# A change to a kernel

A Trainium2 kernel in Tile. Each change is traced through the code before it is run; then its result is given, and at the end why.

## The reference

~~~python
import math
import jax, jax.numpy as jnp
from jax import lax
import numpy as np
D_MODEL = 1024
BATCH = 1
SEQ = 512
DEPTH = 2
HEAD_DIM = 64
A_GROUPS = ((128, 1), (512, 4), (2048, 16))
A_HEADS_PER_GROUP = 4
A_HEADS = A_HEADS_PER_GROUP * len(A_GROUPS)
A_WIDTH = A_HEADS * HEAD_DIM
B_HEADS = D_MODEL // HEAD_DIM
B_WIDTH = B_HEADS * HEAD_DIM
N_A = DEPTH // 2
N_B = DEPTH - N_A
D_FF = 2816
CONV_W = 3
ROPE_DIM = HEAD_DIM // 4
ROPE_THETA = 500000.0
BLK = 128
EPS = 1e-6
NEG = -1e30
kernel_name = "yoco_dilated_fox_convffn_trunk"
def rms_norm(x, g):
    x32 = x.astype(jnp.float32)
    y = x32 * lax.rsqrt(jnp.mean(x32 * x32, axis=-1, keepdims=True) + EPS)
    return (y * g.astype(jnp.float32)).astype(x.dtype)
def rope_tables(T):
    pos = jnp.arange(T, dtype=jnp.float32)
    inv = ROPE_THETA ** (-jnp.arange(0, ROPE_DIM, 2, dtype=jnp.float32) / ROPE_DIM)
    ang = pos[:, None] * inv[None, :]
    return jnp.cos(ang), jnp.sin(ang)
def apply_rope(t, cos, sin):
    half = ROPE_DIM // 2
    c = cos[None, :, None, :].astype(t.dtype)
    s = sin[None, :, None, :].astype(t.dtype)
    x1 = t[..., :half]
    x2 = t[..., half:ROPE_DIM]
    return jnp.concatenate([x1 * c - x2 * s, x2 * c + x1 * s, t[..., ROPE_DIM:]], axis=-1)
def banded_attention(q, k, v, n_back):
    N, L, H, D = q.shape
    nb = L // BLK
    qb = q.reshape(N, nb, BLK, H, D)
    kb = k.reshape(N, nb, BLK, H, D)
    vb = v.reshape(N, nb, BLK, H, D)
    def with_prev(t):
        prev = jnp.pad(t[:, :-1], ((0, 0), (1, 0), (0, 0), (0, 0), (0, 0)))
        return jnp.concatenate([prev, t], axis=2)
    kc, vc = with_prev(kb), with_prev(vb)
    s = jnp.einsum('nbqhd,nbkhd->nbhqk', qb, kc).astype(jnp.float32) * (D ** -0.5)
    rel = (jnp.arange(BLK)[:, None] + BLK) - jnp.arange(2 * BLK)[None, :]
    band = (rel >= 0) & (rel <= n_back)
    has_prev = (jnp.arange(nb)[:, None, None] > 0) | (jnp.arange(2 * BLK)[None, None, :] >= BLK)
    mask = band[None] & has_prev
    s = jnp.where(mask[None, :, None], s, NEG)
    m = jnp.max(s, axis=-1, keepdims=True)
    p = jnp.exp(s - m)
    l = jnp.sum(p, axis=-1, keepdims=True)
    o = jnp.einsum('nbhqk,nbkhd->nbqhd', (p / l).astype(v.dtype), vc)
    lse = (m + jnp.log(l))[..., 0]
    return o.reshape(N, L, H, D), lse.transpose(0, 1, 3, 2).reshape(N, L, H)
def dilated_mixer(xn, w_qkv, w_o, cos, sin):
    B, T, _ = xn.shape
    qkv = xn @ w_qkv
    q, k, v = jnp.split(qkv, 3, axis=-1)
    q = apply_rope(q.reshape(B, T, A_HEADS, HEAD_DIM), cos, sin)
    k = apply_rope(k.reshape(B, T, A_HEADS, HEAD_DIM), cos, sin)
    v = v.reshape(B, T, A_HEADS, HEAD_DIM)
    G = A_HEADS_PER_GROUP
    outs, lses = [], []
    for g, (window, r) in enumerate(A_GROUPS):
        L = T // r
        Lp = -(-L // BLK) * BLK
        def gather(t):
            t = t[:, :, g * G:(g + 1) * G].reshape(B, L, r, G, HEAD_DIM)
            t = t.transpose(0, 2, 1, 3, 4).reshape(B * r, L, G, HEAD_DIM)
            return jnp.pad(t, ((0, 0), (0, Lp - L), (0, 0), (0, 0)))
        o, lse = banded_attention(gather(q), gather(k), gather(v), window // r)
        o = o[:, :L].reshape(B, r, L, G, HEAD_DIM).transpose(0, 2, 1, 3, 4).reshape(B, T, G, HEAD_DIM)
        lse = lse[:, :L].reshape(B, r, L, G).transpose(0, 2, 1, 3).reshape(B, T, G)
        outs.append(o)
        lses.append(lse)
    alpha = jax.nn.softmax(jnp.stack(lses, axis=0), axis=0)
    o = jnp.concatenate([outs[g] * alpha[g][..., None].astype(outs[g].dtype)
                         for g in range(len(A_GROUPS))], axis=2)
    return o.reshape(B, T, A_WIDTH) @ w_o
def fox_mixer(xn, w_q, w_o, k, v, c):
    B, T, _ = xn.shape
    q = (xn @ w_q).reshape(B, T, B_HEADS, HEAD_DIM)
    c_t = c.transpose(0, 2, 1)
    scale = HEAD_DIM ** -0.5
    outs = []
    for i in range(T // BLK):
        q0, q1 = i * BLK, (i + 1) * BLK
        s = jnp.einsum('bqhd,bkhd->bhqk', q[:, q0:q1], k[:, :q1]).astype(jnp.float32) * scale
        s = s + (c_t[:, :, q0:q1, None] - c_t[:, :, None, :q1])
        causal = jnp.arange(q0, q1)[:, None] >= jnp.arange(q1)[None, :]
        s = jnp.where(causal, s, NEG)
        p = jax.nn.softmax(s, axis=-1).astype(v.dtype)
        outs.append(jnp.einsum('bhqk,bkhd->bqhd', p, v[:, :q1]))
    o = jnp.concatenate(outs, axis=1)
    return o.reshape(B, T, B_WIDTH) @ w_o
def conv_ffn(xn, w_up, cw, cb, w_down):
    a = xn @ w_up
    T = a.shape[1]
    ap = jnp.pad(a, ((0, 0), (CONV_W - 1, 0), (0, 0)))
    a = sum(ap[:, j:j + T] * cw[j] for j in range(CONV_W)) + cb
    gate, val = jnp.split(a, 2, axis=-1)
    return (jax.nn.gelu(gate, approximate=True) * val) @ w_down
def setup_inputs(seed: int = 0) -> dict:
    key = jax.random.key(seed)
    ks = jax.random.split(key, 14)
    def nrm(k, shape, fan_in):
        return jax.random.normal(k, shape, jnp.float32) * fan_in ** -0.5
    return {
        "x": jax.random.normal(ks[0], (BATCH, SEQ, D_MODEL), jnp.float32),
        "norm_gains": 1.0 + 0.05 * jax.random.normal(ks[1], (DEPTH, 4, D_MODEL), jnp.float32),
        "w_qkv_a": nrm(ks[2], (N_A, D_MODEL, 3 * A_WIDTH), D_MODEL),
        "w_o_a": nrm(ks[3], (N_A, A_WIDTH, D_MODEL), A_WIDTH),
        "w_q_b": nrm(ks[4], (N_B, D_MODEL, B_WIDTH), D_MODEL),
        "w_o_b": nrm(ks[5], (N_B, B_WIDTH, D_MODEL), B_WIDTH),
        "kv_norm": 1.0 + 0.05 * jax.random.normal(ks[6], (D_MODEL,), jnp.float32),
        "w_kvf": nrm(ks[7], (D_MODEL, 2 * B_WIDTH + B_HEADS), D_MODEL),
        "b_f": 3.0 + 0.5 * jax.random.normal(ks[8], (B_HEADS,), jnp.float32),
        "w_up": nrm(ks[9], (DEPTH, D_MODEL, 2 * D_FF), D_MODEL),
        "conv_w": nrm(ks[10], (DEPTH, CONV_W, 2 * D_FF), CONV_W),
        "conv_b": 0.01 * jax.random.normal(ks[11], (DEPTH, 2 * D_FF), jnp.float32),
        "w_down": nrm(ks[12], (DEPTH, D_FF, D_MODEL), D_FF),
    }
def reference(x, norm_gains, w_qkv_a, w_o_a, w_q_b, w_o_b, kv_norm, w_kvf, b_f,
              w_up, conv_w, conv_b, w_down):
    B, T, _ = x.shape
    cos, sin = rope_tables(T)
    h = x
    k_sh = v_sh = c_sh = None
    for l in range(DEPTH):
        g = norm_gains[l]
        if l < N_A:
            mix = dilated_mixer(rms_norm(h, g[0]), w_qkv_a[l], w_o_a[l], cos, sin)
        else:
            if l == N_A:
                kvf = rms_norm(h, kv_norm) @ w_kvf
                k_sh = kvf[..., :B_WIDTH].reshape(B, T, B_HEADS, HEAD_DIM)
                v_sh = kvf[..., B_WIDTH:2 * B_WIDTH].reshape(B, T, B_HEADS, HEAD_DIM)
                log_f = jax.nn.log_sigmoid((kvf[..., 2 * B_WIDTH:] + b_f).astype(jnp.float32))
                c_sh = jnp.cumsum(log_f, axis=1)
            j = l - N_A
            mix = fox_mixer(rms_norm(h, g[0]), w_q_b[j], w_o_b[j], k_sh, v_sh, c_sh)
        h = h + rms_norm(mix, g[1])
        f = conv_ffn(rms_norm(h, g[2]), w_up[l], conv_w[l], conv_b[l], w_down[l])
        h = h + rms_norm(f, g[3])
    return h
_drawn_inputs = setup_inputs
def setup_inputs(seed=0):
    import zlib
    import numpy as np
    out = dict(_drawn_inputs(seed))
    spreads = {}
    factors = {'conv_b': 4.734}
    for name, (base, spread) in spreads.items():
        noise = np.random.default_rng([zlib.crc32(name.encode()), seed]).standard_normal(out[name].shape)
        drawn = base * np.exp(spread * noise) if base else spread * noise
        out[name] = __import__('jax').numpy.asarray(drawn.astype(out[name].dtype))
    for name, factor in factors.items():
        out[name] = (out[name] * factor).astype(out[name].dtype)
    return out
~~~

## The kernel

This version passes the check below. Parts that the changes do not touch are left out, as marked.

~~~python
from contextlib import ExitStack
import concourse.bass as bass
import concourse.tile as tile
from concourse import mybir
from concourse.masks import make_identity
from concourse._compat import with_exitstack
F32 = mybir.dt.float32
F32R = mybir.dt.float32r
BF16 = mybir.dt.bfloat16
AF = mybir.ActivationFunctionType
ALU = mybir.AluOpType
D = 1024
T = 512
NB = 4
KD = D // 128
HD = 64
DFF = 2816
NF = DFF // 128
EPS = 1e-6
# ... lines 20 to 26 stand in the diff
        self.ahead, self.ahead_dma = 4, 2
        self.raw, self.ready, self.half_done = {}, {}, []
        self.n_dma = self.n_split = self.n_get = 0
    def load(self, n):
        while self.n_dma < min(n, len(self.pieces)):
            raw = self.new_raw(self.n_dma)
            for dst, src in self.pieces[self.n_dma](raw):
                self.nc.sync.dma_start(dst, src)
            self.raw[self.n_dma] = raw
            self.n_dma += 1
    def high(self):
        if self.n_split < len(self.pieces):
            self.load(self.n_split + 1 + self.ahead_dma)
            raw, pair = self.raw.pop(self.n_split), self.new_pair()
            self.nc.scalar.copy(pair[:, 0], raw)
            self.half_done.append((raw, pair))
    def low(self):
        if self.half_done:
            raw, pair = self.half_done.pop()
            self.nc.vector.tensor_tensor(pair[:, 1], raw, pair[:, 0].bitcast(F32), ALU.subtract)
            self.ready[self.n_split] = (pair[:, 0], pair[:, 1])
            self.n_split += 1
    def take(self, k):
        self.load(self.n_split + k + self.ahead_dma)
        raws = [self.raw.pop(self.n_split + i) for i in range(k)]
        self.n_split += k
        return raws
    def high_added(self):
        self.load(self.n_split + 1 + self.ahead_dma)
        raw, pair = self.raw.pop(self.n_split), self.new_pair()
        self.nc.scalar.copy(pair[:, 0], raw)
        self.nc.scalar.activation(pair[:, 1], raw, AF.Copy, scale=-1.0)
        self.nc.gpsimd.dma_start(pair[:, 1], raw, accum_op=ALU.add)
        self.ready[self.n_split] = (pair[:, 0], pair[:, 1])
        self.n_split += 1
    def split(self, n):
        while self.n_split < min(n, len(self.pieces)):
            self.high()
            self.low()
    def get(self):
        self.n_get += 1
        self.split(self.n_get + self.ahead - 1)
        return self.ready.pop(self.n_get - 1)
@with_exitstack
def trunk_kernel(ctx, tc, x, norm_gains, w_qkv_a, w_o_a, w_q_b, w_o_b, kv_norm, w_kvf, b_f,
                 w_up, conv_w, conv_b, w_down, rope, out):
    nc = tc.nc
    act, dve, pool, pe, sp = nc.scalar, nc.vector, nc.gpsimd, nc.tensor, nc.sync
    cst = ctx.enter_context(tc.tile_pool(name="cst", bufs=1))
    p8 = ctx.enter_context(tc.tile_pool(name="p8", bufs=17))
    p4 = ctx.enter_context(tc.tile_pool(name="p4", bufs=9))
    p2 = ctx.enter_context(tc.tile_pool(name="p2", bufs=6))
    sml = ctx.enter_context(tc.tile_pool(name="sml", bufs=6))
    psp = ctx.enter_context(tc.tile_pool(name="psp", bufs=8, space=bass.MemoryType.PSUM))
    def t8(shape, dt=F32, name="t8"):
        return p8.tile(shape, dt, tag="t8", name=name)
    def t4(shape, dt=F32, name="t4"):
        return p4.tile(shape, dt, tag="t4", name=name)
    def t2(shape, dt=F32, name="t2"):
        return p2.tile(shape, dt, tag="t2", name=name)
    def bank(shape, name="bank"):
        return psp.tile(shape, F32, tag="ps", name=name)
    def small(n, name):
        return sml.tile([128, n], F32, tag=name, name=name)
    xv, outv = x[0], out[0]
    def cols(w, k0, nk, c0, nc_):
        return w[k0 * 128:(k0 + nk) * 128, c0:c0 + nc_].rearrange("(k p) c -> p k c", p=128)
    wqkv = w_qkv_a[0]
    pieces = []
    def add(f):
        pieces.append(f)
    for g in range(3):
        for s in range(4):
            def f(raw, g=g, s=s):
                v = raw.rearrange("p (k c) -> p k c", k=2)
                return [(v[:, :, 0:256], cols(wqkv, 2 * s, 2, g * 256, 256)),
                        (v[:, :, 256:512], cols(wqkv, 2 * s, 2, 768 + g * 256, 256))]
            add(f)
        if g == 0:
            for s in range(2):
                add(lambda raw, s=s: [(raw.rearrange("p (k c) -> p k c", k=4),
                                       cols(wqkv, 4 * s, 4, 1536, 256))])
    for s in range(4):
        add(lambda raw, s=s: [(raw.rearrange("p (k c) -> p k c", k=2), cols(wqkv, 2 * s, 2, 1792, 512))])
    def add_rows(w, chunks):
        for kc in chunks:
            add(lambda raw, kc=kc: [(raw, w[kc * 128:(kc + 1) * 128, :])])
    def add_cols(w, c):
        add(lambda raw, c=c: [(raw.rearrange("p (k c) -> p k c", k=8), cols(w, 0, 8, c, 128))])
    dT = [tc.dram_tile([ND, 128, 2048], F32, name=f"dT{l}") for l in range(2)]
    def add_ffn(l):
        for c in range(NF):
            add_cols(w_up[l], c * 128)
            add_cols(w_up[l], DFF + c * 128)
        for j in range(ND):
            add(lambda raw, j=j: [(raw[:, 0:512], w_down[l][j * 256:j * 256 + 128, 0:512]),
# ... lines 123 to 129 stand in the diff
        for s in range(4):
            add(lambda raw, hf=hf, s=s: [(raw.rearrange("p (k c) -> p k c", k=2),
                                          cols(w_kvf, 2 * s, 2, 1024 + hf * 512, 512))])
            if hf == 1 and s == 0:
                add_cols(w_q_b[0], 0)
        if hf == 0:
            for c in range(8):
                add_cols(w_kvf, c * 128)
    for c in range(1, 8):
        add_cols(w_q_b[0], c * 128)
    add_rows(w_o_b[0], range(8))
    add_ffn(1)
    early = []
    def new_raw(n):
        if n >= 6:
            return t4([128, 1024], name="wraw")
        if n % 2 == 0:
            early.append(t8([128, 2, 1024], name="wearly"))
        return early[-1][:, n % 2]
    W = Weights(nc, new_raw, lambda: t8([128, 2, 1024], F32R, name="w"), pieces)
    ctx.enter_context(tc.manual_schedule())
    h = cst.tile([128, NB, D], F32, name="h")
    def load_x(b):
        sp.dma_start(h[:, b, :], xv[b * 128:(b + 1) * 128, :])
    def load_gain(src, name):
        t = t4([128, D], name=name)
        sp.dma_start(t, bass.AP(tensor=src.tensor, offset=src.offset, ap=[[0, 128], [1, D]]))
        return t
    eps_t = cst.tile([128, 1], F32, name="eps_t")
    dve.memset(eps_t, EPS)
    g_row = t4([1, D], name="g_row")
    sp.dma_start(g_row, norm_gains[0:1, 0, :])
    ones = sml.tile([1, 128], F32R, tag="ones", name="ones", bufs=1)
    dve.memset(ones.bitcast(F32), 1.0)
    zero = t2([128, 512], BF16, name="zero")
    dve.memset(zero, 0.0)
    warm = bank([128, 512], name="warm")
    def warm_up(n):
        for i in range(n):
            pe.matmul(warm, zero[:, 0:128], zero, start=True, stop=True)
    load_x(0)
    W.load(2)
    load_x(1)
    W.load(3)
    load_x(2)
    W.load(4)
    rp = t4([128, 8, 32], name="rope")
    sp.dma_start(rp, rope)
    load_x(3)
    act.activation(sml.tile([128, 1], F32, tag="sd", name="warm"), eps_t, AF.Sqrt)
    ident = cst.tile([128, 128], F32, name="ident")
    make_identity(nc, ident)
    gr = t4([1, D], F32R, name="gain_h"), t4([1, D], F32R, name="gain_l")
    dve.tensor_copy(gr[0], g_row)
    dve.tensor_tensor(gr[1], g_row, gr[0].bitcast(F32), ALU.subtract)
    gain0 = [bank([128, 512], name="gain00") for _ in range(2)]
    warm_up(4)
    for part in range(2):
        for i in range(2):
            pe.matmul(gain0[i], ones, gr[part][:, i * 512:(i + 1) * 512], start=part == 0, stop=part == 1)
    warm_up(5)
    mask0 = cst.tile([128, 256], F32, name="mask0")
    mask2 = cst.tile([128, 128], F32, name="mask2")
    pool.memset(mask0, 0.0)
    pool.affine_select(mask0[:, 0:128], mask0[:, 0:128], pattern=[[1, 128]], compare_op=ALU.is_ge,
                       fill=NEG, base=0, channel_multiplier=-1)
    pool.affine_select(mask0[:, 128:256], mask0[:, 128:256], pattern=[[-1, 128]], compare_op=ALU.is_ge,
                       fill=NEG, base=0, channel_multiplier=1)
    same = cst.tile([128, 4], F32, name="same")
    dve.tensor_reduce(same, ident.rearrange("p (a c) -> p c a", c=4), axis=mybir.AxisListType.X, op=ALU.add)
    dve.tensor_scalar(same, same, -NEG, NEG, ALU.mult, ALU.add)
    dve.tensor_tensor(mask2.rearrange("p (a c) -> p a c", c=4),
                      mask0[:, 128:256].rearrange("p (a c) -> p a c", c=4),
                      same[:, None, :].to_broadcast([128, 32, 4]), ALU.add)
    def mm3(o, ah, al, bh, bl, first, last, shared=False):
        pe.matmul(o, ah, bh, start=first, stop=False, skip_group_check=shared)
        pe.matmul(o, ah, bl, start=False, stop=False, skip_group_check=shared)
# ... lines 207 to 267 left out
        for kc in range(KD):
# ... lines 269 to 271 left out
    class Proj:
# ... lines 273 to 279 left out
        def step(self, kc, b, hf, part=slice(0, 512)):
# ... lines 281 to 288 left out
        def both(self, kc, b):
            if (kc, b) not in self.done:
                self.done.add((kc, b))
                for hf in range(2):
                    self.step(kc, b, hf)
        def finish(self, bd, ahead, hook=None):
            n = self.KC - self.R
            if hook is None:
                for kc in range(self.begin, n):
                    for b in range(NB):
                        self.both(kc, b)
                    self.w[kc] = None
            else:
                self.weight(n - 1)
                for b in range(NB):
                    if b == 2:
                        hook()
                    for kc in range(n):
                        self.both(kc, b)
            for b in range(NB):
# ... lines 309 to 376 left out
    class Final:
        narrow = (NB - 1, 1)
        def __init__(self, gain_mix):
            self.mix = Mix(gain_mix)
        def out(self, b):
            self.mix.add(b, H2, lambda s: sp.dma_start(outv[b * 128:(b + 1) * 128, s], h[:, b, s]))
# ... lines 383 to 404 left out
    def load_conv(l):
        rows = t2([44, 4, 128], name="cv_rows")
        for j in range(3):
            sp.dma_start(rows[:, j, :], conv_w[l, j].rearrange("(c p) -> c p", p=128))
        sp.dma_start(rows[:, 3, :], conv_b[l].rearrange("(c p) -> c p", p=128))
# ... lines 410 to 417 left out
    def down_sums(pairs, place, queue, behind):
        live, n = [], len(pairs)
        for i in range(n + 1 + behind):
            if i < n:
                l, j = pairs[i]
                a, b = place()
                live.append((a, b))
                r = w_down[l][j * 256:j * 256 + 256, :].rearrange("(c p) d -> c p d", p=128)
                sp.dma_start(a, r[0])
                sp.dma_start(b[:, 0:512], r[1, :, 512:1024])
                sp.dma_start(b[:, 512:1024], r[1, :, 0:512])
            if 1 <= i <= n:
                a, b = live[i - 1]
                dve.tensor_tensor(a[:, 0:512], a[:, 512:1024], a[:, 0:512], ALU.subtract)
                dve.tensor_tensor(a[:, 512:1024], b[:, 0:512], a[:, 512:1024], ALU.subtract)
                dve.tensor_tensor(b[:, 0:512], b[:, 0:512], a[:, 0:512], ALU.subtract)
                dve.tensor_tensor(b[:, 512:1024], b[:, 512:1024], b[:, 0:512], ALU.subtract)
            i -= 1 + behind
            if i >= 0:
                l, j = pairs[i]
                for q, t in enumerate(live[i]):
                    queue.dma_start(dT[l][j, :, q * 1024:q * 1024 + 1024], t)
            yield
    def in_one():
        t = t8([128, 2, 1024], name="dsums")
        return t[:, 0], t[:, 1]
    def in_two():
        return [t4([128, 1024], name="dsums") for _ in range(2)]
    def ffn(l, bd, cp, nxt, ahead):
        hD = tc.dram_tile([NF, 128, T], F32, name="hD")
        hraw, hs, hc = {}, {}, {}
        def load_h(j):
            if j < NF // 2:
                hraw[j] = t4([128, 2, T], name="hraw")
                sp.dma_start(hraw[j], hD[2 * j:2 * j + 2].rearrange("c p t -> p c t"))
# ... lines 453 to 552 left out
        def pair_load(j):
            if j < ND:
                keep[j] = k = t8([128, 1536], name="dkeep")
                sp.dma_start(k[:, 0:512], hD[2 * j])
                sp.dma_start(k[:, 1024:1536], hD[2 * j + 1])
# ... lines 558 to 572 left out
        def load_t4(j):
            if j < ND:
                t4r[j] = t2([128, 512], name="dt4")
                sp.dma_start(t4r[j], dT[l][j, :, 1536:2048])
        def pair_two(j):
            r1, = W.take(1)
            load_t4(j + 1)
            k, r4 = keep.pop(j), t4r.pop(j)
            w, ac = (t8([128, 2, 1024], F32R, name="w") for _ in range(2))
            t4p = t4([128, 2, 512], F32R, name="wsum")
            act.copy(w[:, 0], r1)
            dve.tensor_tensor(k[:, s2_], k[:, a12], k[:, s2_], ALU.subtract)
            act.copy(t4p[:, 0], r4)
            act.copy(ac[:, 0, 0:768], k[:, 768:1536])
            dve.tensor_tensor(w[:, 1], r1, w[:, 0].bitcast(F32), ALU.subtract)
            dve.tensor_tensor(t4p[:, 1], r4, t4p[:, 0].bitcast(F32), ALU.subtract)
            dve.tensor_tensor(ac[:, 1, 0:768], k[:, 768:1536], ac[:, 0, 0:768].bitcast(F32), ALU.subtract)
            two[j] = ac, w, t4p
        db = {}
        def product_of(o, ac, q, w, c, bp, first):
            s = slice(q * 256 + bp * 128, q * 256 + bp * 128 + 128)
            mm3(o, ac[:, 0, s], ac[:, 1, s], w[:, 0, c], w[:, 1, c], first, False, True)
        def mul_one(j, bp):
            wa, wb, ac = one[j]
            for key, q, w, c in (((bp, 0), 0, wa, H[0]), ((bp, 1), 3, wb, H[1]),
                                 ((bp + 2, 0), 2, wb, H[0]), ((bp + 2, 1), 1, wa, H[1])):
                if j == 0:
                    db[key] = bank([128, 512], name="acc")
                product_of(db[key], ac, q, w, c, bp, j == 0)
        def combine_one(bp):
            a, b, c, d = db[bp, 0], db[bp, 1], db[bp + 2, 0], db[bp + 2, 1]
            p1, u, u3 = (t2([128, 512], name="dsum") for _ in range(3))
            act.copy(p1, a)
            dve.tensor_tensor(u, b, p1, ALU.add)
            dve.tensor_tensor(c, c, u, ALU.add)
            act.copy(u3, c)
            dve.tensor_tensor(b, d, u, ALU.add)
            dve.tensor_tensor(d, d, u3, ALU.add)
        def mul_two(j, bp):
            ac, w, t4p = two[j]
            product_of(db[bp, 0], ac, 1, w, H[0], bp, False)
            product_of(db[bp + 2, 0], ac, 2, t4p, H[0], bp, False)
            product_of(db[bp, 1], ac, 0, w, H[1], bp, False)
        def run(steps):
            for _ in steps:
                pass
        def down_pairs(po):
            n = 2 * ND
            pair_highs(3)
            for bp in range(2):
                for j in range(2):
                    mul_one(j, bp)
            for j in range(1, ND - 2):
                if j > 1:
                    mul_one(j, 0)
                    mul_one(j, 1)
                if j + 3 < ND:
                    pair_sums(j + 3)
                    pair_lows(j + 2)
                    pair_highs(j + 3)
                    if j + 3 == ND - 1:
                        load_h(ND)
                elif j + 3 == ND:
                    pair_lows(j + 2)
                if j == ND - 3:
                    W.high_added()
            W.high_added()
            prep(ND)
            load_t4(0)
            for bp in range(2):
                for j in (ND - 2, ND - 1):
                    mul_one(j, bp)
                combine_one(bp)
            one.clear()
            W.n_get += n
            pair_two(0)
            for bp in range(2):
                for kc in (n, n + 1):
                    for b in (bp, bp + 2):
# ... lines 652 to 671 stand in the diff
                    mul_two(j, bp)
                del two[j]
        def half_mm(o, w, x, s, start):
            for k in range(4):
                mm3(o, w[:, 0, k, :], w[:, 1, k, :], x[0][:, k, s], x[1][:, k, s], start and k == 0, k == 3, True)
        def up(w, o, kcs):
            wh, wl = (t.rearrange("p (k c) -> p k c", k=8) for t in w)
            for kc in kcs:
                bh, bl = xs(xT, kc, ALL)
                mm3(o, wh[:, kc, :], wl[:, kc, :], bh, bl, kc == 0, kc == KD - 1)
        base = W.n_get
        first = first_products(bd, 4)
        xT = bd.xT
        post(0, first[0:2])
        post(1, first[2:4])
        W.ahead = 1
        W.split(base + 8)
        extra = sums_in()
        begun = None
        before = None
        for c in range(2, NF):
            if c == NF - 4:
                pair_load(0)
            steps = weights(c + 2) if c + 2 < NF else iter(())
            banks = [bank([128, T], name="up") for _ in range(2)]
            if c in SEVEN:
                w = halves.pop(c)
                W.n_get += 2
                x11, x21, x22 = [(xT[0][i], xT[1][i], s) for i, s in ((0, LO), (1, LO), (1, HI))]
                o1, o2, o3, o4 = banks[0][:, LO], banks[0][:, HI], banks[1][:, LO], banks[1][:, HI]
                s1, s12, s17 = (t2([128, 256], name="csum") for _ in range(3))
                def prod(o, a, x, start=False):
                    half_mm(o, w[a], x[0:2], x[2], start)
                prod(o1, "A11", x11, True)
                prod(o2, "S2", (*XB, HI))
                prod(o3, "S3", (*XA, HI), True)
                product()
                bb = taps(*before)
                act.copy(s1, o1)
                next(steps)
                dve.tensor_tensor(s12, o2, s1, ALU.add)
                dve.tensor_tensor(s17, o3, s1, ALU.add)
                glu(before[0], bb)
                prod(o1, "A12", x21)
                prod(o2, "S1", (*XA, LO))
                prod(o3, "A22", (*XB, LO))
                next(steps)
                next(steps, None)
                dve.tensor_tensor(o4, o2, s17, ALU.add)
                begun = W.get(), bank([128, T], name="up")
                up(*begun, range(4))
                prod(o2, "S4", x22)
                next(steps, None)
                dve.tensor_tensor(o3, o3, s12, ALU.add)
                next(steps, None)
                dve.tensor_tensor(o2, o2, s1, ALU.add)
            else:
                for s in range(2):
                    if s == 0 and begun:
                        w, banks[0] = begun
                        up(*begun, range(4, KD))
                        begun = None
                    else:
                        up(W.get(), banks[s], range(KD))
                    if s == 0 and before:
                        post(*before, (lambda: pair_lows(0)) if c == NF - 1 else None)
                        if c >= NF - 2:
                            pair_highs(c - NF + 2)
                            pair_sums(c - NF + 3)
                    next(steps, None)
                    next(extra, None)
            run(steps)
            before = c, banks
            if c == NF - 3:
                pair_sums(0)
        post(*before, lambda: pair_lows(1))
# ... lines 748 to 752 left out
        po = Proj(NF, 4, get_act, 2 * ND, db)
        down_pairs(po)
        W.ahead = 4
        po.finish(nxt, ahead)
# ... lines 757 to 838 left out
    def stat_order():
        sd = tc.dram_tile([T, 8], F32, name="sd")
        sp.dma_start(sd.rearrange("(b p) c -> p b c", p=128), st0)
        sp.dma_start(st[:, 0], sd.rearrange("(l r) c -> l r c", r=4))
# ... lines 843 to 903 left out
                    kc == 0, kc == KD - 1)
            if b == 1:
                V[0] = t4([128, 4, 256], name="V0")
            if b % 2:
                act.copy(V[0][:, b - 1:b + 1, :], banks[b // 2])
                for f in between[b // 2]:
                    f()
    def later(f, *a):
        return lambda: f(*a)
    L = later
    W.ahead = 1
    ws, qk_banks = {}, {}
    def norm0(b):
        xn[b] = normed(b, rstd_h(b), gain0)
    def transpose0(b):
        transpose_in(b, xn.pop(b), xT)
    def qk0(b, *pieces):
        if b not in qk_banks:
            qk_banks[b] = bank([128, T], name="qk_ps")
        for s in pieces:
            if s not in ws:
                ws[s] = [t.rearrange("p (k c) -> p k c", k=2) for t in W.get()]
            wh, wl = ws[s]
            for k in range(2):
                kc = 2 * s + k
                ah, al = ax(0, b, kc)
                mm3(qk_banks[b], ah, al, wh[:, k, :], wl[:, k, :], kc == 0, kc == KD - 1)
    norm0(0)
    W.split(1)
    transpose0(0)
    W.split(2)
    qk0(0, 0)
    norm0(1)
    qk0(0, 1)
    W.split(3)
    transpose0(1)
    qk0(0, 2)
    norm0(2)
    qk0(1, 0)
    W.split(4)
    qk0(1, 1, 2)
    transpose0(2)
    qk0(0, 3)
    norm0(3)
    qk0(1, 3)
    qk_post(0, 0, qk_banks[0])
    qk_post(0, 1, qk_banks[1])
    reorder(0, 1)
    qk0(2, 0, 1)
    transpose0(3)
    qk0(2, 2, 3)
    W.split(5)
    qk_post(0, 2, qk_banks[2])
    qk0(3, 0, 1, 2, 3)
    W.ahead = 4
    W.split(6)
    qk_post(0, 3, qk_banks[3])
    reorder(2, 3)
    def wide_proj(g, name, post, between):
        banks = [bank([128, T], name=name) for _ in range(4)]
        for s in range(4):
            w = W.get()
            wh, wl = (t.rearrange("p (k c) -> p k c", k=2) for t in w)
            for b in range(4):
                for k in range(2):
                    kc = 2 * s + k
                    ah, al = ax(g, b, kc)
                    mm3(banks[b], ah, al, wh[:, k, :], wl[:, k, :], kc == 0, kc == KD - 1)
                if s == 3:
                    post(g, b, banks[b])
            for f in between[s]:
                f()
            next(down0, None)
    def v_post(g, b, o):
        if b == 0:
            for i in (1, 2):
# ... lines 980 to 986 stand in the diff
        [L(p_transpose, 0, 0)],
        [L(scores, 0, 2), L(scores, 0, 3), L(p_transpose, 0, 1)],
        [L(p_transpose, 0, 2)],
        [stat_order, L(p_transpose, 0, 3)]])
    wide_proj(2, "qk_ps", qk_post, [
        [L(qk_transpose, 1, 0), L(qk_transpose, 1, 1)],
        [L(qk_transpose, 1, 2), L(scores, 1, 0), L(scores, 1, 1)],
        [L(qk_transpose, 1, 3), L(p_transpose, 1, 0)],
        [L(scores, 1, 2), L(scores, 1, 3), L(p_transpose, 1, 1)]])
    wide_proj(1, "v_ps", v_post, [
        [L(qk_transpose, 2, 0), L(qk_transpose, 2, 1), L(p_transpose, 1, 2)],
        [L(qk_transpose, 2, 2), L(qk_transpose, 2, 3), L(scores, 2, 0), L(scores, 2, 1), L(p_transpose, 1, 3)],
        [L(scores, 2, 2), L(scores, 2, 3), L(p_transpose, 2, 0)],
        [factors, L(p_transpose, 2, 1), L(p_transpose, 2, 2), L(p_transpose, 2, 3)]])
    for g in range(2):
        for pr in range(2):
            pv(g, pr)
    weigh(0, 0)
    weigh(0, 1)
    combine(0, 0)
    pv(2, 0)
    pv(2, 1)
    weigh(1, 0)
    combine(0, 1)
    weigh(1, 1)
    combine(1, 0)
    weigh(2, 0)
    combine(1, 1)
    weigh(2, 1)
    rows = load_conv(0)
    grow = t2([16, 128], name="g_rows")
    sp.dma_start(grow[0:8, :], kv_norm.rearrange("(k p) -> k p", p=128))
    sp.dma_start(grow[8:16, :], norm_gains[1, 0].rearrange("(k p) -> k p", p=128))
    gcol = sml.tile([128, 16], F32, tag="gcol", name="gcol", bufs=1)
    cp = []
    def late():
        combine(2, 0)
        combine(2, 1)
        cp.append(conv_columns(rows))
        pg = bank([128, 16], name="g_ps")
        pe.transpose(pg, grow, ident[:16, :16])
        dve.tensor_copy(gcol, pg)
    bd = Boundary(load_gain(norm_gains[0, 1], "gain01"), load_gain(norm_gains[0, 2], "gain02"), "xb")
    Proj(6, 4, lambda kc: (OT[kc // 2][:, 0, kc % 2, :], OT[kc // 2][:, 1, kc % 2, :])).finish(bd, 4, late)
    bd2 = SharedBoundary(load_gain(norm_gains[0, 3], "gain03"), gcol, "xk")
    ffn(0, bd, cp[0], bd2, 4)
    wf = t2([128, 8, 16], name="wf")
    sp.dma_start(wf, w_kvf[:, 2048:2064].rearrange("(k p) c -> p k c", p=128))
    wfh = sml.tile([128, 8, 16], F32R, tag="wfh", name="wfh", bufs=1)
    wfl = sml.tile([128, 8, 16], F32R, tag="wfl", name="wfl", bufs=1)
    dve.tensor_copy(wfh, wf)
    dve.tensor_tensor(wfl, wf, wfh.bitcast(F32), ALU.subtract)
    bfc = sml.tile([16, 1], F32, tag="bfc", name="bfc", bufs=1)
    sp.dma_start(bfc, b_f.rearrange("(p o) -> p o", o=1))
    kst = {}
    def halves(hh):
        own = slice(64 * hh, 64 * hh + 64)
        return own, slice(64 - 64 * hh, 128 - 64 * hh)
    def keys(c):
        o = bank([128, T], name="k_ps")
        feat_mm(W.get(), bd2.xT, o, ALL)
        if c % 2 == 0:
            kst[c // 2] = t8([128, 4, T], F32R, name=f"kst{c // 2}")
        ts = [kst[(2 * c + hh) // 4][:, (2 * c + hh) % 4, :] for hh in range(2)]
        for hh in range(2):
            own, _ = halves(hh)
            act.copy(ts[hh][own], o[own])
        for hh in range(2):
            own, other = halves(hh)
            dve.tensor_tensor(ts[hh][other], o[own], ts[hh][own].bitcast(F32), ALU.subtract)
    Vt = {}
    def values(banks, w, s, blocks):
        for b in blocks:
            for k in range(2):
                kc = 2 * s + k
                ah, al = xs(bd2.xT, kc, slice(b * 128, b * 128 + 128))
# ... lines 1063 to 1072 left out
    W.ahead = 1
    for sp_, blocks in ((0, (0, 1)), (2, (0, 1)), (0, (2,)), (2, (2,)), (0, (3,)), (2, (3,))):
# ... lines 1075 to 1077 left out
            for s in (sp_, sp_ + 1):
                values(banks, wv[s], s, (b,))
            if (sp_, b) == (2, 0):
                bd2.transpose(2)
        if (sp_, blocks) == (0, (2,)):
            bd2.transpose(3)
            W.ahead = 3
        if blocks[0] > 1:
            W.split(min(W.n_split + 1, W.n_get + W.ahead))
        if sp_ == 2 and blocks[-1] > 1:
            for bb in (blocks[0] - 2, blocks[0]):
                keep_values(0, bb, banks[bb])
    del wv
    cks = {}
    def load_ck(j):
        t = t4([128, 2, T], name="ck")
        s = cd[2 * j:2 * j + 2, :]
        sp.dma_start(t, bass.AP(tensor=s.tensor, offset=s.offset, ap=[[0, 128], [T, 2], [1, T]]))
        cks[j] = t
    qT = {}
    qps = {}
    def q_part(j, i):
        if j >= 8:
            return
        if i == 0:
            qps[j] = (bank([128, T], name="q_ps"), [t.rearrange("p (k c) -> p k c", k=8) for t in W.get()])
        o, (wh, wl) = qps[j]
        for kc in (2 * i, 2 * i + 1):
            bh, bl = xs(xTq, kc, ALL)
            mm3(o, wh[:, kc, :], wl[:, kc, :], bh, bl, kc == 0, kc == KD - 1)
    def q_high(j):
        if j >= 8:
            return
        o = qps[j][0]
        qT[j] = t = t8([128, 2, 2, T], F32R, name="qst")
        for hh in range(2):
            own, _ = halves(hh)
            act.copy(t[own, 0, hh], o[own])
    def q_low(j):
        if j >= 8:
            return
        o, t = qps.pop(j)[0], qT[j]
        for hh in range(2):
            own, other = halves(hh)
            dve.tensor_tensor(t[other, 0, hh], o[own], t[own, 0, hh].bitcast(F32), ALU.subtract)
        pool.dma_start(t[0:64, 1], t[64:128, 0])
        pool.dma_start(t[64:128, 1], t[0:64, 0])
    c8 = t2([16, T], name="c8")
    def gates():
        fo = bank([16, T], name="f_ps")
        for kc in range(KD):
            bh, bl = xs(bd2.xT, kc, ALL)
            mm3(fo, wfh[:, kc, :], wfl[:, kc, :], bh, bl, kc == 0, kc == KD - 1)
        z = t2([16, T], name="z")
        act.activation(z, fo, AF.Identity, bias=bfc)
        yield
        u = t2([16, T], name="u")
        e = t2([16, T], name="e")
        dve.tensor_scalar(u, z, -1.0, None, ALU.mult)
        dve.tensor_tensor(u, u, z, ALU.min)
        act.activation(e, u, AF.Exp)
        yield
        dve.tensor_scalar(u, e, 1.0, None, ALU.add)
        dve.scalar_tensor_tensor(e, u, -1.0, e, ALU.add, ALU.subtract)
        dve.tensor_scalar(z, z, 0.0, None, ALU.min)
        lg = t2([16, T], name="lg")
        act.activation(lg, u, AF.Ln)
        dve.reciprocal(u, u)
        yield
        dve.tensor_tensor(e, e, u, ALU.mult)
        dve.tensor_tensor(lg, lg, e, ALU.subtract)
        dve.tensor_tensor(z, z, lg, ALU.subtract)
        dve.memset(u, 1.0)
        yield
        dve.tensor_tensor_scan(c8, u, z, 0.0, ALU.mult, ALU.add)
        dve.tensor_scalar(c8, c8, 8.0, None, ALU.mult)
        yield
# ... lines 1155 to 1161 stand in the diff
            if kc % 4 == 0:
                for part, name in zip(xTq, ("xqh", "xql")):
                    part.append(t8([128, 4, T], F32R, name=f"{name}{kc // 4}"))
# ... lines 1165 to 1171 stand in the diff
    cqp = bank([128, 4, 16], name="cq_ps")
    for b in range(4):
        pe.transpose(cqp[:, b, :], c8[:, b * 128:(b + 1) * 128], ident[:16, :16])
    cq = sml.tile([128, 4, 16], F32, tag="cq", name="cq", bufs=1)
    dve.tensor_copy(cq, cqp)
    banks = [bank([128, 512], name="v_ps") for _ in range(4)]
    for s in range(4):
        values(banks, value_weight(), s, range(4))
        next(down1, None)
        if s == 0:
            W.ahead = 2
            q_part(0, 0)
            q_part(0, 1)
            load_ck(0)
        elif s == 1:
            q_part(0, 2)
        elif s == 2:
            q_part(0, 3)
            q_high(0)
            q_low(0)
    for b in range(4):
        keep_values(1, b, banks[b])
    prob = {}
    bia = {}
    def f_bias(j, i):
        n = (i + 1) * 128
        bias = t4([128, 2, T], name="bias")
        for hh in range(2):
            hd = 2 * j + hh
            pool.tensor_scalar(bias[:, hh, :n], cks[j][:, hh, :n], -1.0, cq[:, i, hd:hd + 1], ALU.mult, ALU.add)
        pool.affine_select(bias[:, :, n - 128:n], bias[:, :, n - 128:n], pattern=[[0, 2], [-1, 128]],
                           compare_op=ALU.is_ge, fill=NEG, base=0, channel_multiplier=1)
        bia[j, i] = bias
    def f_scores(j, i):
        n = (i + 1) * 128
        nn = max(n, 256)
        if i < 2:
            o = bank([128, 2, 256], name="s_ps")
            s = [o[:, hh] for hh in range(2)]
        else:
            s = [bank([128, T], name="s_ps") for _ in range(2)]
        for hh in range(2):
            hd = 2 * j + hh
            k = kst[hd // 4][:, hd % 4, :nn]
            for m in range(2):
                pe.matmul(s[hh][:, :nn], qT[j][:, m, hh, i * 128:(i + 1) * 128], k, start=m == 0, stop=m == 1)
        return s
    def f_exp(j, i, s):
        n = (i + 1) * 128
        bias = bia.pop((j, i))
        p = t4([128, 2, T], name="prob")
        nm, ls = small(2, "nm"), small(2, "ls")
        for hh in range(2):
            dve.tensor_tensor_reduce(p[:, hh, :n], s[hh][:, :n], bias[:, hh, :n], -0.125, BIG, ALU.add, ALU.min,
                                     nm[:, hh:hh + 1])
            act.activation(p[:, hh, :n], p[:, hh, :n], AF.Exp, bias=nm[:, hh:hh + 1], scale=-1.0,
                           accum_out=ls[:, hh:hh + 1])
        prob[j, i] = (p, ls)
    def f_norm(j, i):
        n = (i + 1) * 128
        p, ls = prob[j, i]
        rl = small(2, "rl")
        dve.reciprocal(rl, ls)
        for hh in range(2):
            dve.tensor_scalar(p[:, hh, :n], p[:, hh, :n], rl[:, hh:hh + 1], None, ALU.mult)
    pT = {}
    def f_transpose(j, i):
        p, _ = prob.pop((j, i))
        for hh in range(2):
            if i >= 2 or hh == 0:
                o = bank([128, 4, 128], name="pT_ps")
                t = t2([128, 4, 128], name="pT")
            k0 = (i + 1) * hh if i < 2 else 0
            for k in range(i + 1):
                pe.transpose(o[:, k0 + k, :], p[:, hh, k * 128:(k + 1) * 128], ident)
            if i >= 2 or hh == 1:
# ... lines 1248 to 1272 left out
    po = Proj(8, 4, lambda kc: (OTb[kc // 2][:, 0, kc % 2, :], OTb[kc // 2][:, 1, kc % 2, :]))
    wo = W.n_get + 7
    fill = [(kc, b) for b in range(2) for kc in range(4)]
    W.ahead, W.ahead_dma = 1, 1
    for i in range(3):
        q_part(1, i)
        if i == 0:
            W.split(W.n_get + 1)
    f_bias(0, 0)
    N = len(units)
    for n in range(N + 3):
# ... lines 1284 to 1304 left out
        if n >= N + 3 - len(fill):
            po.both(*fill[n - N - 3 + len(fill)])
# ... lines 1307 to 1313 left out
        if live and (i == 1 if j < 6 else (j, i) >= (6, 1) and W.n_split < wo + 4):
            W.high()
    f_out_low(7)
    W.ahead, W.ahead_dma = 4, 2
    cp = conv_columns(load_conv(1))
    bd = Boundary(load_gain(norm_gains[1, 1], "gain11"), load_gain(norm_gains[1, 2], "gain12"), "xc")
    po.finish(bd, 4)
    ffn(1, bd, cp, Final(load_gain(norm_gains[1, 3], "gain13")), 0)
_INS = ["x", "norm_gains", "w_qkv_a", "w_o_a", "w_q_b", "w_o_b", "kv_norm", "w_kvf", "b_f",
        "w_up", "conv_w", "conv_b", "w_down"]
# ... lines 1324 to 1352 left out
~~~

## The check

Each version is built for the chip and then run in the instruction-level simulator with its race detector on. The run must end, and the outputs must be finite and agree with the reference within bounds. A version can fail by a data race, a semaphore race, a deadlock, NaN or inf, wrong values, a read of memory that it has not written, or a refusal by the build. The simulator fills memory that was never written with NaN and refuses most reads of bytes that still belong to an earlier tile. Tile gives a tile its slot at its first write; tiles of one tag take their slots in the order in which the code first writes them, while other ready work may be reordered; a deadlock over slots is found when the kernel is built.

## Change 1, to the kernel above

~~~diff
--- before.py
+++ after.py
@@ -20,7 +20,7 @@
 NEG = -1e30
 BIG = 3.0e38
 SEVEN = range(6, 19, 2)
-ND = 7
+ND = 8
 class Weights:
     def __init__(self, nc, new_raw, new_pair, pieces):
         self.nc, self.new_raw, self.new_pair, self.pieces = nc, new_raw, new_pair, pieces
@@ -123,7 +123,7 @@
                                   (raw[:, 512:1024], dT[l][j, :, 0:512])])
             add(lambda raw, j=j: [(raw, dT[l][j, :, 512:1536])])
         plain = [*range(2 * ND, NF)]
-        add_rows(w_down[l], [*plain[:2], 1, 3, *plain[2:4], *range(5, 2 * ND, 2), *plain[4:]])
+        add_rows(w_down[l], [*plain[:2], *range(1, 2 * ND, 2), *plain[2:]])
     add_rows(w_o_a[0], range(6))
     add_ffn(0)
     for hf in range(2):
@@ -652,20 +652,10 @@
                         po.both(kc, b)
             pair_two(1)
             for j in range(ND):
-                if j == 2:
-                    W.n_get += 2
-                    pair_two(j + 1)
-                    for kc in (n + 2, n + 3):
-                        for b in range(NB):
-                            po.both(kc, b)
-                if j == 1:
-                    W.split(W.n_split + 1)
-                    W.split(W.n_split + 1)
-                    pair_two(2)
-                if 2 <= j < ND - 2:
+                if j < ND - 2:
                     pair_two(j + 2)
                 if j == ND - 1:
-                    W.n_get += ND - 2
+                    W.n_get += ND
                 if j >= ND - 2:
                     W.split(W.n_split + 2)
                 for bp in range(2):
@@ -980,7 +970,7 @@
                 V[i] = t4([128, 4, 256], name=f"V{i}")
         act.copy(V[1][:, b, :], o[:, 0:256])
         dve.tensor_copy(V[2][:, b, :], o[:, 256:512])
-    down0 = down_sums([(0, j) for j in range(ND)] + [(1, j) for j in range(3)], in_one, sp, 1)
+    down0 = down_sums([(0, j) for j in range(ND)] + [(1, j) for j in range(10 - ND)], in_one, sp, 1)
     v_proj0([[L(qk_transpose, 0, 0), L(qk_transpose, 0, 1)],
              [L(qk_transpose, 0, 2), L(qk_transpose, 0, 3), L(scores, 0, 0), L(scores, 0, 1)]])
     wide_proj(1, "qk_ps", qk_post, [
@@ -1155,7 +1145,7 @@
     cd = tc.dram_tile([16, T], F32, name="cd")
     xTq = [], []
     gate = gates()
-    down1 = down_sums([(1, j) for j in range(3, ND)], in_two, pool, 0)
+    down1 = down_sums([(1, j) for j in range(10 - ND, ND)], in_two, pool, 0)
     for c in range(8):
         keys(c)
         for kc in range(2 * c, min(2 * c + 2, KD)):
@@ -1165,7 +1155,7 @@
             bd2.second(xTq, kc)
         if 1 <= c <= 5:
             next(gate)
-        if c in (0, 1):
+        if c in (0, 1, 2):
             next(down1)
         if c == 6:
             sp.dma_start(cd, c8)
~~~

### Trace

1. The hunks in order.
   - `ND = 7` becomes 8. This sets the shape of `dT`, the pair loops in `down_pairs`, `prep(ND)`/`load_h(ND)`, and `Proj(NF, 4, get_act, 2 * ND, db)`.
   - `add_rows` gets a new row order for the tail pieces (tag `t4` raws).
   - The `down_pairs` tail loses the `j == 1` and `j == 2` blocks. `pair_two(j + 2)` now starts at j = 0, and `W.n_get` jumps by ND (tags `t8`, `t4`, `t2`).
   - `down0` covers 8 + 2 pairs (tag `t8`, queue sp).
   - `down1` covers pairs 2..7 (tag `t4`, queue gpsimd).
   - `next(down1)` runs also at c = 2.

2. Piece order. `plain` is 16..21. The list is 16, 17, then 1, 3, ..., 15, then 18..21: 14 rows after 16 pair pieces. Relative to the first pair piece, indices 16, 17 are rows 16, 17; 18..25 are the odd rows; 26..29 are rows 18..21. No row is missing: the even rows below 16 come in the pair pieces through `w_down[l][j * 256:j * 256 + 128, 0:512]` and `dT`. For j = 7 the sums read up to row 2047 of 2816, in bounds.

3. Do the consumers take that order? The main loop is `range(1, 6)`. At j = 1 it does sums(4), lows(3), highs(4); at j = 4, sums(7), lows(6), highs(7) and `load_h(8)`; at j = 5, `j + 3 == ND` gives lows(7) and then `W.high_added()`. The bodies of the pair functions are left out; the index relation makes the two `high_added` calls pieces 16 and 17. `mul_one` runs for 0, 1, then 2..5, then 6 and 7: each pair once per `bp`.

4. Tail. `W.n_get += n` adds 16. `pair_two(0)` takes index 18 (row 1). The `po.both` loop covers kc 16 and 17, whose two `get` calls would pop ready 16 and 17; with `W.ahead` 1 their `split` target is below `n_split`, so nothing extra is split. `pair_two(1)` takes 19 (row 3). At j = 0 `pair_two(2)` takes row 5, at j = 3 row 11, at j = 5 `pair_two(7)` takes row 15. At j = 6 `W.split(W.n_split + 2)` makes 26 and 27, at j = 7 28 and 29. `W.n_get += ND` moves 18 to 26. So `finish`, whose n is 22 - 4 = 18, finds kc 16 and 17 in `done` and its last four are rows 18..21. The removed blocks carried kc n + 2 and n + 3, which would now be 18 and 19 and belong to `finish`.

5. Is `two[j]` always written before `mul_two(j, bp)`? j = 0 and 1 come from the explicit calls, j = 2 from trip 0, j = 7 from trip 5. `keep.pop(j)` and `t4r.pop(j)`: `load_t4(0)` precedes, and each `pair_two` calls `load_t4(j + 1)`, which stops at `j < ND`. Each name has its writer.

6. Activations for kc 16 and 17: hD chunk 8. `load_h(ND)` loads `hD[16:18]`, and `prep(ND)` follows. `load_h` allows j < 11. The body of `prep` is left out; its argument is now the chunk that the first `po.both` calls need, the same relation as 7 had to kc 14, 15.

7. Slots of `t8`, 17 of them. `keep[j]` lives from `pair_load` until `pair_two(j)`, so now all eight stay alive. `one[j]` is `wa, wb, ac`, each indexed as two parts of 1024 columns, so taken as three slots. Does the eighth keep tile overflow? At the start `pair_highs(3)` comes before any `mul_one`: up to 12 slots of `one` plus keeps 0..3, perhaps 4: 16 or 17, independent of ND. At j = 3: `one` 4, 5, 6 is 9 slots and keeps at most 8: 17. At j = 4: `one` 5, 6, 7 and keeps 0..7: 17 again. The three slots for `one[7]` come from `one[4]`, whose last reads `mul_one(4, 1)` stand earlier in the code. At j = 5 `one[5]` has gone: 6 + 8 + 1 = 15; after the second `high_added`, 16. If `prep` takes one `t8` that is 17. It fits with no spare; if `prep` took two, the printed lines could not settle it.

8. After `mul_one(7, 1)` both `one` tiles are free: 8 keeps, 2 pairs, perhaps 1 for `prep`. `pair_two(0)` and `pair_two(1)` add 4 and release two keeps. At j = 0 three `two` sets hold 6 with keeps 3..7: 11. No pressure there.

9. Slots of `t4`, nine. At j = 0 the three `wsum` tiles live together, with at most three raws (`ahead_dma` 2) and the `hraw` tiles. The reads that free a raw (`act.copy(w[:, 0], r1)` and the subtract) are issued within the same `pair_two`, and `mul_two(0)` needs only sets already written, so no wait runs backwards. `t2`: `t4r` for j and j + 1 plus three `dsum` tiles stay within six on the printed lines.

10. PSUM: `db` holds four banks, keyed (0..3, 0..1) in `mul_one` and given to `Proj` as before. `mul_two` passes first False, onto banks that `combine_one` wrote. The Trainium skill states that VectorE writes leave the written bits alone and that a matmul without the first flag adds where the bit is set. The earlier `mul_one` matmuls set those bits across the whole columns, so the combined sums are added to.

11. `down0`: n = 10 as before, 12 trips. `wide_proj` calls `next` 12 times over three calls (four each). The last store, `live[9]`, comes at i = 11: trip 12. All ten are stored. `dT[0][7]` goes out at i = 9.

12. `down1`: n = 6, behind 0, so i = 0..6, seven trips. Calls: c = 0, 1, 2 is three, and the values loop gives four: seven. The bare `next(down1)` at c = 2 is the third trip and cannot run out. At s = 3, i = 6 does the differences of pair 7 and stores it. `dT[1][2..7]` is thus complete, and `down0` gave `dT[1][0]` and `dT[1][1]`. One call fewer would have left `dT[1][7]` unwritten.

13. `t4` in that stretch: pair i is loaded while i - 1 is being combined and stored, four slots, plus `ck` from s = 0 and raws under `ahead` 2. That peak now comes also at s = 2, after `load_ck`. The stores that free pair i - 1 are issued in the same trip, so later first writes wait only on work already issued. The DRAM write on the gpsimd queue and the read on sp meet on tile `dT`, which the framework tracks.

14. Weighing. Piece indices, `n_get`, trip counts and first writers all agree with 8. The riskiest new access is the eighth `keep` tile beside nine `one` slots, closed by the release of `one[4]` at `mul_one(4, 1)` with 17 slots. The remaining doubt is what the unseen `prep` allocates, where a slot deadlock would be the first failure. The forecast is a pass.

Verdict before the run: it passes the check (chance of passing: 75 in 100).

### Result

The version passed the check.

## Why change 1 passed

A near version produced NaN or inf:

~~~text
NonfiniteError: dT1_76 has 65536 nan elements, 100%
~~~

From that version to this one:

~~~diff
--- before.py
+++ after.py
@@ -971,5 +971,5 @@
         act.copy(V[1][:, b, :], o[:, 0:256])
         dve.tensor_copy(V[2][:, b, :], o[:, 256:512])
-    down0 = down_sums([(0, j) for j in range(ND)] + [(1, j) for j in range(3)], in_one, sp, 1)
+    down0 = down_sums([(0, j) for j in range(ND)] + [(1, j) for j in range(10 - ND)], in_one, sp, 1)
     v_proj0([[L(qk_transpose, 0, 0), L(qk_transpose, 0, 1)],
              [L(qk_transpose, 0, 2), L(qk_transpose, 0, 3), L(scores, 0, 0), L(scores, 0, 1)]])
@@ -1146,5 +1146,5 @@
     xTq = [], []
     gate = gates()
-    down1 = down_sums([(1, j) for j in range(3, ND)], in_two, pool, 0)
+    down1 = down_sums([(1, j) for j in range(10 - ND, ND)], in_two, pool, 0)
     for c in range(8):
         keys(c)
~~~

The easiest place to break is the supply of trips to `down_sums`, a rule that comes from the code: its loop is `range(n + 1 + behind)`, and a pair is stored only after `i -= 1 + behind`. `down0` has behind 1 and is driven by `next(down0, None)` in `wide_proj`, four times in each of three calls: 12 trips. That serves n = 10 exactly.

With `ND = 8`, `(1, j) for j in range(10 - ND)` gives 8 + 2 = 10 pairs, and the last store, `live[9]`, falls at i = 11, the twelfth trip. `down1` takes pairs 2 to 7: n = 6, behind 0, seven trips, met by three `next(down1)` calls at c = 0, 1, 2 and four `next(down1, None)` calls.

The near version kept `range(3)`: 11 pairs need 13 trips, so pair (1, 2) was loaded and combined but never stored, and its `down1` began at 3. Nothing wrote `dT[1][2]`. The message names `dT1_76` with 65536 NaN elements, 100%, which is 128 × 512: a 512-column slice of one pair, likely the piece load of `dT[l][j, :, 0:512]`. A generator that is left before its last trip raises nothing, so building alone does not show the loss. The old `ND = 7` also made 7 + 3 = 10 pairs.

On a chip. No chip run of this version is shown, and a pass in the simulator leaves that open.

The trace in hindsight. Steps 11 and 12 decided it: 12 trips for ten pairs in `down0`, seven for six in `down1`. Step 14 ranked the eighth `keep` tile as riskiest instead, while the near run failed on the trip count.

Step 10 is false: "`db` holds four banks, keyed (0..3, 0..1)". Those keys make eight banks, four for each `bp`, which is all of `psp` with `bufs=8`. Its "onto banks that `combine_one` wrote" is also too wide: `mul_two` adds to `db[bp, 0]` as well, which `combine_one` only reads.

Steps 3, 6, 7 and 8 rest on left-out bodies (`pair_sums`, `pair_highs`, `prep`). The pass settles their open doubt: no slot deadlock arises, whatever `prep` allocates.

To carry over. When a constant changes how many items a hand-stepped generator handles, count its trips, with the lag of its store, against the `next` calls that drive it. Too few `next` calls raise nothing, with a default or without one, so follow the last item to its store.
